# A change to a kernel

A Trainium2 kernel in raw Bass. Each change is traced through the code before it is run; then its result is given, and at the end why.

## The inputs

From the reference program:

~~~python
D_MODEL = 1024
BATCH = 1
SEQ = 128
DEPTH = 4
DEC_BATCH = 1
DEC_SEQ = 256
PAST_LEN = 128
GRID_W = 64
N_MIXERS = 3
N_ATTN_LAYERS = (DEPTH + 2) // 3
N_POOL_LAYERS = (DEPTH + 1) // 3
N_RET_LAYERS = DEPTH // 3
HEAD_DIM = 128
N_HEADS = D_MODEL // HEAD_DIM
N_KV_HEADS = 2
Q_BLOCK = 128
ROPE_THETA = 10000.0
POOL_WINDOWS = (2, 4, 8, 16)
POOL_GROUP = D_MODEL // 4
RET_HEADS = 8
RET_DK = D_MODEL // RET_HEADS
RET_DV = 2 * RET_DK
RET_CHUNK = 128
N_GROUPS = 4
EXPERTS_PER_GROUP = 4
N_EXPERTS = N_GROUPS * EXPERTS_PER_GROUP
D_EXPERT = 256
TOP_K_IN_GROUP = 2
EPS = 1e-6
kernel_name = 'hybrid_diffusion_trunk_step'
~~~

The reference program's inputs, by name, type and shape:

~~~text
x_prompt: float32 [1, 128, 1024]
x_sample: float32 [1, 256, 1024]
cache_k: float32 [1, 2, 128, 2, 128]
cache_v: float32 [1, 2, 128, 2, 128]
state_ret: float32 [1, 1, 2, 8, 128, 256]
c: float32 [1, 1024]
c_ctx: float32 [1024]
norm1: float32 [4, 1024]
norm2: float32 [4, 1024]
w_ada: float32 [4, 1024, 6144]
b_ada: float32 [4, 6144]
attn_w_qkv: float32 [2, 1024, 1536]
attn_q_norm: float32 [2, 128]
attn_k_norm: float32 [2, 128]
attn_w_o: float32 [2, 1024, 1024]
pool_w: float32 [1, 4, 256, 256]
pool_scale: float32 [1, 1024]
ret_w_in: float32 [1, 1024, 6144]
ret_decay_logit: float32 [1, 2, 8]
ret_norm: float32 [1, 2048]
ret_w_out: float32 [1, 2048, 1024]
moe_w_router_g: float32 [4, 1024, 4]
moe_b_router_g: float32 [4, 4]
moe_w_router_e: float32 [4, 1024, 16]
moe_b_router_e: float32 [4, 16]
moe_w_gate: float32 [4, 16, 1024, 256]
moe_w_up: float32 [4, 16, 1024, 256]
moe_w_down: float32 [4, 16, 256, 1024]
norm_f: float32 [1024]
~~~

## The kernel

This version passes the check below. Parts that the changes do not touch are left out, as marked.

~~~python
from contextlib import ExitStack
import numpy as np
D = 1024
KD = D // 128
SEQ, DEC, PAST = 128, 256, 128
TILES = (SEQ + DEC) // 128
T = TILES * 128
COND = (0, 1, 1)
DEPTH = 4
HEADS, KV, HD = 8, 2, 128
NQKV = (HEADS + 2 * KV) * HD
NQK = HEADS + KV
RH, RK, RV = 8, 128, 256
GROUPS, PER = 4, 4
EXPERTS = GROUPS * PER
FE = 256
CAP = 64
SLOTS = 2 * CAP
PAIRS = EXPERTS // 2
SUB = 32
ROWS = PAIRS + 1
QUADS = 6
UNITS = 4 * QUADS
# ... lines 24 to 30 stand in the diff
PW = PAD + SEQ + PAD + PAD + DEC + PAD
POFF = (PAD, 3 * PAD + SEQ, 3 * PAD + SEQ + 128)
WINDOWS = (2, 4, 8, 16)
def shape_constants():
    p = np.arange(128, dtype=np.float32)
    ident = np.eye(128, dtype=np.float32)
    tri = (p[:, None] < p[None, :]).astype(np.float32)
    iota = np.broadcast_to(p, (128, 128))
    sel = (p[:, None] % 32 == np.arange(2)[None, :]).astype(np.float32)
# ... lines 40 to 46 left out
    first = np.broadcast_to(CAP + SUB * np.arange(UNITS, dtype=np.float32), (128, UNITS))
    slot0 = CAP * np.arange(EXPERTS, dtype=np.float32)
    past0 = EXPERTS * CAP - CAP - slot0
    base = np.concatenate([ident, tri, iota, sel, tie, caps, halfpow, quad, steps, lower, first,
# ... lines 51 to 70 left out
def expert_layouts(inputs):
    both = np.stack([np.asarray(inputs["moe_w_" + n]) for n in ("gate", "up")], axis=2)
    both = both.reshape(DEPTH, EXPERTS, 2, 128, 2, KD // 2, FE).transpose(4, 0, 1, 3, 2, 5, 6)
    down = np.asarray(inputs["moe_w_down"]).reshape(DEPTH, EXPERTS, 2, 128, D).transpose(0, 1, 3, 2, 4)
    return {"gate_up_halves": np.ascontiguousarray(both).reshape(2, DEPTH, EXPERTS, 128, KD * FE),
            "down_rows": np.ascontiguousarray(down).reshape(DEPTH, EXPERTS, 128, 2 * D)}
def build_trunk(nc, A, O, depth=DEPTH):
# ... lines 78 to 81 left out
    ds = bass.ds
    PE, V, S, G = nc.tensor, nc.vector, nc.scalar, nc.gpsimd
    size = lambda shape: 4 * int(np.prod(shape))
    top = [-(-nc.sbuf_base // 64) * 64]
    def place(name, shape, dt=F, at=None):
        off = top[0] if at is None else at
        if at is None:
# ... lines 89 to 92 left out
    x = keep("x", [TILES, D])
    ring_at = top[0]
    panel = [keep(f"panel{i}", [KD, 512]) for i in range(4)]
    gu_ring = [place(f"gate_up_weights{i}", [2, 2, KD // 2, FE], at=ring_at + i * size([KD, 512]))[0] for i in range(4)]
    dn_at = top[0]
    dn_ring = [keep(f"down_weights{i}", [2, D]) for i in range(4)]
    dn2_at = dn_at + 2 * size([2, D])
    ada_ring = panel[2:4] + [place("ada_panel_third", [KD, 512], at=dn_at)[0]]
    gate_at = top[0]
    gate_bc = keep("mixer_gate", [2, D])
    tmp_at = top[0]
    tmp = keep("residual_term", [2, 512])
    mraw = keep("ada_raw", [DEPTH, 48, 2])
# ... lines 106 to 109 left out
    cond = keep("cond_columns", [KD, 62])
# ... lines 111 to 113 left out
    mpan = keep("ada_panel_rows", [WIDE])
# ... lines 115 to 155 left out
    (rqkv, rg, rkd, rqf, rqb, rST, rs0, rs1, rso, rof, kret), _ = region(
        ("ret_qkv_sb", [TILES, 512]), ("ret_gate", [TILES, RV]), ("ret_k_decayed", [4, RK]),
        ("ret_q_fwd", [2, 128]), ("ret_q_bwd", [2, 128]), ("ret_scoresT", [TILES, 128]),
        ("ret_state_in", [2, RV]), ("ret_state_mid", [2, RV]), ("ret_state_out", [2, RV]),
        ("ret_o", [TILES, RV]), ("k_ret_sb", [6 * 128 + 2]), start=mix0)
# ... lines 161 to 182 left out
    ident, tri, iota = kb[:, 0:128], kb[:, 128:256], kb[:, 256:384]
    sel = kb[:, 384:386]
# ... lines 185 to 193 left out
    biasT = vT[:, 96:288]
    ps = [nc.alloc_psum_tensor(f"bank{i}", [128, 512], F) for i in range(8)]
    sems = {}
    def sem(name):
        if name not in sems:
            sems[name] = nc.alloc_semaphore(name)
        return sems[name]
    panels = [("ada", 0, 0), ("ada", 0, 1)]
    in_retention = lambda l: l == 2
    FIRST_ADA = 4
    STATIC_ADA = 3 * WIDE_P
    WOVEN = STATIC_ADA - 5
    STACKS = ((0, FIRST_ADA), (FIRST_ADA, WIDE_P), (WIDE_P, 2 * WIDE_P), (2 * WIDE_P, WOVEN), (WOVEN, STATIC_ADA))
# ... lines 207 to 224 left out
    LATE = [i for i in range(4) if i != first_panel["mix", 1] % 2]
    def released(s):
        kind, l, i = panels[s]
        if kind == "ada":
            return sem("ada_product"), l * WIDE_P + i + 1
# ... lines 230 to 248 left out
        CREDIT.update(ret_in_sb=1, ret_gate_sb=1, ret_yT_sb=1, ret_O_ps=1, state_stored=16)
# ... lines 250 to 253 left out
    def atleast(eng, name, n):
        eng.wait_ge(sem(name), n + CREDIT.get(name, 0))
# ... lines 256 to 271 left out
    def load_panel(sp, s, src_of, i=0, per=0):
        dst = panel[s % 2]
# ... lines 274 to 276 left out
    def panel_source(kind, l, i):
        a = l // 3
        if kind == "ada":
            width = WIDE if l < 3 else ADA_N
            return lambda d: [(d[:, :, 0:width], ada_w[l, :, :, ds(i * width, width)])]
# ... lines 282 to 291 left out
    def ret_qkv_source(h):
        return lambda d: [(d[:, :, 0:RK], rin_w[0, :, :, ds(h * RK, RK)]),
                          (d[:, :, RK:2 * RK], rin_w[0, :, :, ds(h * RK + RH * RK, RK)]),
                          (d[:, :, 2 * RK:512], rin_w[0, :, :, ds(h * RV + 2 * RH * RK, RV)])]
    def ret_gate_source(h):
        return lambda d: [(d[:, :, 0:RV], rin_w[0, :, :, ds(h * RV + 2 * RH * RK + RH * RV, RV)])]
    def at_e(w, l, e):
        return w[l, e] if isinstance(e, int) else w[l, ds(e, 1)].rearrange("o p c -> (o p) c")
# ... lines 300 to 304 left out
    def load_down(sp, l, e, slot, landed):
        sp.dma_start(dn_ring[slot][:], at_e(dn_w, l, e).rearrange("p (c n) -> p c n", n=D)).then_inc(sem(landed), 16)
    def load_row(sp, l, q, e0, e1, ready=(None, None)):
        for half in range(2):
            for s, e in enumerate((e0, e1)):
                if half == 0 and ready[s] is not None:
# ... lines 311 to 316 left out
    def _(sp):
        def load_ada(idx):
            l, i = divmod(idx, WIDE_P)
            d, a = panel_source("ada", l, i)(panel[idx] if idx < 2 else ada_ring[(idx - 2) % 3])[0]
            if idx >= 5:
                sp.wait_ge(sem("ada_product"), idx - 2)
            sp.dma_start(d, a).then_inc(sem(f"panel_landed{idx}" if idx < 2 else f"ada_landed{(idx - 2) % 3}"), 48)
        def load_late(idx):
            j = (idx - 2) % 3
            d, a = panel_source("ada", 2, idx - 2 * WIDE_P)(panel[LATE[j]])[0]
            if idx >= WOVEN + 3:
                sp.wait_ge(sem("ada_product"), idx - 2)
            sp.dma_start(d, a).then_inc(sem(f"ada_landed{j}"), 48)
        def load_gates(l):
            sp.wait_ge(sem("gate_rows_stored"), 16 * (l - 1))
            for into, v, name in ((gate_bc, 0, "mixer_gate_landed"), (moe_gate, 1, "moe_gate_landed")):
                sp.dma_start(into[:], gate_rows[v:v + 1].broadcast_to([128, 2, D])).then_inc(sem(name), 16)
        def load_next(s):
            sp.wait_ge(*released(s - 2))
# ... lines 336 to 342 stand in the diff
        sp.dma_start(kb[:], A["k_base"]).then_inc(sem("const_landed"), 16)
        load_ada(0)
        load_ada(1)
# ... lines 346 to 349 left out
        f = first_panel["mix", 0]
# ... lines 351 to 361 left out
        for l in range(depth):
            f = first_panel["mix", l]
# ... lines 364 to 373 left out
            if l % 3 == 2:
                for j in range(2):
                    load_ret_ada(l + 1, j, j)
                load_gates(l)
                with sp.Fori(0, RH - 1) as h:
                    sp.wait_ge(sem("ret_qkv"), h + 1)
# ... lines 380 to 391 stand in the diff
            else:
                if l == 0:
                    free = {(idx - 2) % 3: idx + 1 for idx in range(WOVEN - 3, WOVEN)}
                    load_row(sp, l, 0, 0, 1, ((sem("ada_product"), free[0]), (sem("ada_product"), free[1])))
                    sp.wait_ge(sem("ada_product"), free[2])
                    load_row_down(sp, l, 0, 0, 1)
                elif l == 1:
                    for idx in range(WOVEN, STATIC_ADA):
                        load_late(idx)
                    last_late = {LATE[(idx - 2) % 3]: idx + 1 for idx in range(STATIC_ADA - 3, STATIC_ADA)}
                    load_row(sp, l, 0, 0, 1, tuple((sem("ada_product"), last_late[s]) for s in GU_OF[0]))
# ... lines 403 to 410 left out
            load_row(sp, l, 1, 2, 3, tuple(released(last[s]) if s in last else (sem("ada_product"), STATIC_ADA)
# ... lines 412 to 467 left out
        atleast(sp, "state_stored", 16 * RH)
# ... lines 469 to 478 left out
    def pe_broadcast(bank, v, c, half):
        for q in range(4):
            last = PE.matmul(ps[bank][:, q * 128:(q + 1) * 128],
                             mods[:, v * KD + 4 * half + q, c:c + 1].broadcast_to([128, 128]), ident,
                             start=True, stop=True)
        return last
    def pe_gate_bc(pe, n, v, banks):
# ... lines 486 to 503 stand in the diff
            pe.wait_ge(sem(f"panel_landed{idx}"), 48)
        else:
            pe.wait_ge(sem(f"ada_landed{(idx - 2) % 3}"), 48 * ((idx - 2) // 3 + 1))
        src = panel[idx] if idx < 2 else ada_ring[(idx - 2) % 3] if idx < WOVEN else panel[LATE[(idx - 2) % 3]]
        i, (lo, hi) = [(i, s) for i, s in enumerate(STACKS) if s[0] <= idx < s[1]][0]
        at = 30 - 2 * (idx - lo)
        if idx == lo and i:
            atleast(pe, "ada_mod", i)
        for kk in range(2):
            for g in range(4):
                last = PE.matmul(ps[7][32 * g:32 * g + 32, :], cond[:, 2 * g + kk, at:at + 32], src[:, 2 * g + kk, :],
                                 start=idx == lo and kk == 0, stop=idx == hi - 1 and kk == 1)
        last.then_inc(sem("ada_product"), 1)
    def pe_static_columns(pe, i):
        atleast(pe, "ada_evac", i + 1)
        for c in range(WIDE // 128):
            last = PE.matmul(ps[7][:, 32 * c:32 * c + 32], mpan[:, c * 128:(c + 1) * 128], quad, start=True, stop=True)
        last.then_inc(sem("ada_col"), 1)
    def pe_project(pe, s, t, nk, lhs, bank):
        for k in range(nk):
            last = PE.matmul(ps[bank][:], lhs(k, t), panel[s % 2][:, k, :], start=k == 0, stop=k == nk - 1)
        last.then_inc(sem("proj_done"), 1)
    def pe_attention(pe, l):
        f, a = first_panel["mix", l], l // 3
        def turn(heads, banks):
            for h in heads:
# ... lines 530 to 533 left out
                for t in range(TILES):
                    last = PE.transpose(b[:, t * 128:(t + 1) * 128], qkv[:, t, h * HD:(h + 1) * HD], ident)
                if h >= HEADS:
                    last = PE.transpose(b[:, 384:512], ckv[:, 0, (h - HEADS) * HD:(h - HEADS + 1) * HD], ident)
# ... lines 538 to 632 left out
    def pe_pool(pe, l):
        f = first_panel["mix", l]
# ... lines 635 to 642 left out
        for idx in range(WOVEN, STATIC_ADA):
            pe_static_product(pe, idx)
        for half in range(2):
# ... lines 646 to 650 left out
            for t in range(TILES):
                for g in range(2):
                    for c in range(2):
                        q = 2 * (2 * half + g) + c
                        last = PE.matmul(ps[3 * half + t][:, g * 256:(g + 1) * 256],
                                         uT[:, q, POFF[t]:POFF[t] + 128], panel[f % 2][:, q, 0:256],
                                         start=c == 0, stop=c == 1)
                last.then_inc(sem("proj_done"), 1)
# ... lines 659 to 695 stand in the diff
                PE.transpose(ps[5][:, t * 128:(t + 1) * 128], rq[:, t, :], ident)
# ... lines 697 to 703 stand in the diff
                                 rqT[:, t * 128:(t + 1) * 128], start=True, stop=True)
            last.then_inc(sem("ret_S_ps"), 1)
            pe.wait_ge(sem("ret_kd"), h + 1)
            for n, t in enumerate((0, 0, 1, 2)):
# ... lines 708 to 714 stand in the diff
            PE.matmul(ps[7][:, 0:256], rST[:, 0, :], rv[:, 0, :], start=True, stop=True)
            PE.matmul(ps[7][:, 256:512], rST[:, 1, :], rv[:, 1, :], start=True, stop=False)
            PE.matmul(ps[7][:, 256:512], rqf[:, 0, :], rs0[:, 0, :], start=False, stop=False)
            PE.matmul(ps[7][:, 256:512], rqb[:, 0, :], rs1[:, 1, :], start=False, stop=True)
            pe.wait_ge(sem("ret_state_out"), h + 1)
# ... lines 720 to 740 stand in the diff
            for t in range(TILES):
                if (half, part, t) == (1, 1, 2):
                    pe_turn(pe, 2 * l + 1, 0)
                for k in range(8):
                    src = (yTe, yTo)[k % 2]
                    last = PE.matmul(ps[3 * half + t][:], src[:, 4 * part + k // 2, t * 128:(t + 1) * 128],
                                     panel[s % 2][:, k, :], start=part == 0 and k == 0,
                                     stop=part == 1 and k == 7)
                if part == 1:
                    last.then_inc(sem("proj_done"), 1)
            if part == 0:
                last.then_inc(sem("rout_part"), 1)
# ... lines 753 to 764 stand in the diff
        def logits(t):
            pe_hT(pe, n, t)
            for k in range(KD):
# ... lines 768 to 776 left out
        for t in range(TILES):
            for half in range(2):
                for k in range(4):
                    last = PE.transpose(ps[2 * t + half][:, k * 128:(k + 1) * 128],
                                        hT[:, 4 * half + k, t * 128:(t + 1) * 128], ident)
# ... lines 782 to 784 left out
        first = asg[:, 0:1, :].broadcast_to([128, 4, EXPERTS])
        PE.matmul(ps[6][:, 128:144], tri, asg[:, 0, :], start=True, stop=True)
        PE.matmul(ps[6][:, 144:208], ones[:], first, start=True, stop=False)
# ... lines 788 to 796 left out
    def pe_gathered_T(pe, signal):
        for k in range(KD):
            last = PE.transpose(ps[k // 4][:, (k % 4) * 128:(k % 4) * 128 + 128],
                                hgt[:].rearrange("p (c k) -> p k c", k=KD)[:, k, :], ident)
# ... lines 801 to 807 left out
    def pe_act_T(pe, signal):
        for c in range(2):
            last = PE.transpose(ps[3][:, c * 128:c * 128 + 128], act[:, c * 128:(c + 1) * 128], ident)
# ... lines 811 to 829 left out
    def pe_table_T():
        for t in range(TILES):
            last = PE.transpose(ps[4][:, t * 128:(t + 1) * 128], weighted[:, t, :], ident)
# ... lines 833 to 915 left out
    def _(pe):
        pe.wait_ge(sem("vec_landed"), 32)
        pe.wait_ge(sem("const_landed"), 16)
        for a in range(3):
            last = PE.transpose(ps[0][:, a * 96:(a + 1) * 96], vecs[0:96, a, :], ident[0:96, 0:96])
# ... lines 921 to 946 left out
        for half in range(2):
            for q in range(4):
                last = PE.matmul(ps[6 + half][:, q * 128:(q + 1) * 128],
                                 vT[:, 72 + 4 * half + q:73 + 4 * half + q].broadcast_to([128, 128]), ident,
# ... lines 951 to 959 left out
    def _(dve):
        step = Order(dve, "dve_step")
        def finish_mods(l, which):
            for v in which:
                out, raw = mods[:, v * KD:(v + 1) * KD, :], mraw[:, l, v * KD:(v + 1) * KD, :]
                if v in (1, 4):
                    gain = vT[:, (0 if v == 1 else 32) + l * KD:(0 if v == 1 else 32) + (l + 1) * KD]
                    last = V.scalar_tensor_tensor(out, raw, 1.0, gain.unsqueeze(2).broadcast_to([128, KD, 2]), ALU.add, ALU.mult)
                elif v == 2 and l % 3 == 1:
                    last = V.tensor_tensor(out, raw, vT[:, 64:72].unsqueeze(2).broadcast_to([128, KD, 2]), ALU.mult)
# ... lines 970 to 973 left out
        def collect(i):
            lo, hi = STACKS[i]
# ... lines 976 to 978 left out
            atleast(dve, "ada_col", i + 1)
            V.tensor_tensor(mraw[:, l, q, :].rearrange("p (n c) o -> p n c o", c=4),
                            ps[7][:, 0:128].rearrange("p (c n o) -> p n c o", c=4, o=2)[:, 0:n],
# ... lines 982 to 992 stand in the diff
        def diagonal(n, t):
            dve.wait_ge(sem("rstd"), TILES * n + t + 1)
            V.tensor_scalar(diag[:, t, :], ident, rstd[:, t:t + 1], None, ALU.mult).then_inc(sem("diag"), 1)
# ... lines 996 to 1005 left out
        def residual(l):
# ... lines 1007 to 1014 left out
            for m in range(2 * TILES):
# ... lines 1016 to 1019 left out
                elif l:
# ... lines 1021 to 1039 left out
        def attention(l):
# ... lines 1041 to 1045 left out
            for i, (h0, h1) in enumerate(((0, 4), (4, 8), (8, NQK))):
# ... lines 1047 to 1057 left out
                for t in range(TILES):
                    qk3 = qkv[:, t, o].rearrange("p (h d) -> p h d", d=HD)
                    step(V.tensor_tensor(qk3, qk3, rs[:, h0:h1, t:t + 1].broadcast_to([128, nh, HD]), ALU.mult))
                    last = V.tensor_tensor(qk3, qk3, gqk[:, h0 // HEADS, :].unsqueeze(1).broadcast_to([128, nh, HD]), ALU.mult)
# ... lines 1062 to 1079 left out
            def maxima(h):
# ... lines 1081 to 1083 left out
                for u, src in enumerate(units):
                    last = V.tensor_reduce(mx[:, h % 2, u:u + 1], src, AX.X, ALU.max)
# ... lines 1086 to 1103 left out
        def pool(l):
# ... lines 1105 to 1108 left out
            for g, win in enumerate(WINDOWS):
                src = hp[:, 2 * g:2 * g + 2, :]
                bufs, m, lo, hi = (win_a, win_b), 1, 0, PW
                while m < win:
# ... lines 1113 to 1115 left out
                    step(V.tensor_tensor(dst[:, :, lo:hi], src[:, :, lo - a:hi - a], src[:, :, lo + b:hi + b], ALU.add))
                    src, bufs, m = dst, bufs[::-1], 2 * m
                dst = bufs[0][:]
                step(V.tensor_tensor(dst[:, :, PAD:PW - PAD], src[:, :, PAD:PW - PAD],
# ... lines 1120 to 1123 left out
        def decay_tables():
# ... lines 1125 to 1141 left out
            for h in range(RH):
                dve.wait_ge(sem("mask_exp"), 2 * h + 2)
                step(V.tensor_tensor(rMT[:, h, :], rMT[:, h, :], kret[:, 128:256], ALU.mult))
                step(V.tensor_tensor(rof[:, h % 2, 0:128], rof[:, h % 2, 0:128], kret[:, 384:512], ALU.mult))
                V.tensor_tensor(rMT[:, h, :], rMT[:, h, :], rof[:, h % 2, 0:128], ALU.add).then_inc(sem("mask_done"), 1)
        def retention(l):
# ... lines 1148 to 1153 stand in the diff
                V.tensor_copy(rqkv[:, 1, :], ps[1][:]).then_inc(sem("ret_in_sb"), 1)
                atleast(dve, "ret_in_sb", 3 * h + 3)
                for n, (t, d) in enumerate(((0, 0), (0, 1), (1, 0), (2, 1))):
                    last = V.tensor_scalar(rkd[:, n, :], rk[:, t, :], rsm[:, ds(112 + 8 * d + h, 1)], float(RK) ** -0.5,
# ... lines 1158 to 1161 left out
                V.tensor_tensor(rqf[:].rearrange("p t i -> p t i"), ps[5][:, 128:T].rearrange("p (t i) -> p t i", t=2),
                                rdf[:, ds(h, 1), :].broadcast_to([128, 2, 128]), ALU.mult).then_inc(sem("ret_T_sb"), 1)
                V.tensor_tensor(rqb[:], ps[5][:, 128:T].rearrange("p (t i) -> p t i", t=2),
                                rdb[:, ds(h, 1), :].broadcast_to([128, 2, 128]), ALU.mult).then_inc(sem("ret_T_sb"), 1)
                dve.wait_ge(sem("ret_S_ps"), h + 1)
                V.tensor_tensor(rST[:], ps[7][:, 0:T].rearrange("p (t i) -> p t i", t=TILES),
                                rMT[:, ds(h, 1), :].broadcast_to([128, TILES, 128]), ALU.mult).then_inc(sem("ret_S_sb"), 1)
                dve.wait_ge(sem("ret_U_ps"), h + 1)
                dve.wait_ge(sem("state_in"), 16 * h + 16)
# ... lines 1171 to 1177 stand in the diff
                for t in range(TILES):
                    last = V.bn_stats(bst[:, 6 * t:6 * t + 6], outs[t])
                step(last)
                atleast(dve, "ret_gate_sb", h + 1)
                V.tensor_tensor(rg[:], rg[:], rnorm[:, ds(h, 1), :].broadcast_to([128, TILES, RV]), ALU.mult)
# ... lines 1183 to 1186 left out
                    .then_inc(sem("ret_var"), 1)
                dve.wait_ge(sem("ret_rstd"), h + 1)
                for t in range(TILES):
# ... lines 1190 to 1197 stand in the diff
            step(V.tensor_tensor(scratch, scratch, tie.unsqueeze(1).broadcast_to([128, TILES, 4]), ALU.mult))
            step(V.tensor_reduce(scol, scratch, AX.X, ALU.max))
            step(V.tensor_tensor(out, scratch, b(scol), ALU.is_equal))
        scol = rt[:, 424:427]
        def route(l):
# ... lines 1203 to 1209 left out
            b4 = lambda a: a.unsqueeze(2).broadcast_to([128, TILES, 4])
# ... lines 1211 to 1216 left out
            for t in range(TILES):
                last = V.tensor_tensor(prod[:, t], lg[:, t, 4:20].rearrange("p (g e) -> p g e", g=4),
                                       ohg[:, t, :].unsqueeze(2).broadcast_to([128, 4, 4]), ALU.mult)
# ... lines 1220 to 1230 left out
            for t in range(TILES):
                last = V.tensor_tensor(asg[:, t, :].rearrange("p (g e) -> p g e", g=4),
                                       ohg[:, t, :].unsqueeze(2).broadcast_to([128, 4, 4]),
                                       les2[:, t, :].unsqueeze(1).broadcast_to([128, 4, 4]), ALU.mult)
# ... lines 1235 to 1239 left out
            elif l % 3 == 2:
                atleast(dve, "state_stored", 16 * RH)
# ... lines 1242 to 1247 left out
        def units(l):
            nov, incl = rt[:, 144:160], rt[:, 160:176]
            over, nx, ids, first = rt[:, 560:565], rt[:, 566:567], rt[:, 428:428 + UNITS], rt[:, 600:600 + UNITS]
            b = lambda a: a.unsqueeze(1).broadcast_to([128, UNITS, EXPERTS])
            numbers = iota[:, 0:UNITS].unsqueeze(2).broadcast_to([128, UNITS, EXPERTS])
            past = lpart[:, 0:EXPERTS * STEPS].rearrange("p (e k) -> p e k", e=EXPERTS)
            step(V.tensor_tensor(past, counted[:, 48:64].unsqueeze(2).broadcast_to([128, EXPERTS, STEPS]),
                                 steps.unsqueeze(1).broadcast_to([128, EXPERTS, STEPS]), ALU.is_gt))
            step(V.tensor_reduce(nov, past, AX.X, ALU.add))
            sums = lpart[:, 0:EXPERTS * EXPERTS].rearrange("p (a b) -> p a b", a=EXPERTS)
            step(V.tensor_tensor(sums, lower, nov.unsqueeze(1).broadcast_to([128, EXPERTS, EXPERTS]), ALU.mult))
# ... lines 1259 to 1284 left out
        def unit_prompts():
            first, bound = rt[:, 600:600 + UNITS], rt[:, 428:428 + UNITS]
# ... lines 1287 to 1297 left out
        def unit_ranks(t):
            first = rt[:, 600:600 + UNITS]
# ... lines 1300 to 1423 left out
        def more(n, p):
# ... lines 1425 to 1429 left out
            for i in range(4):
                o = slice(SUB * i, SUB * i + SUB)
                V.tensor_tensor(latent[o, ROWS:ROWS + 1], in_sub[o, :], bound[o, ds(4 + 4 * p + i, 1)], ALU.is_ge)                    .then_inc(sem("o_step"), 1)
# ... lines 1433 to 1482 left out
        V.memset(cond[:], 0.0)
# ... lines 1484 to 1489 left out
        for l in range(depth):
# ... lines 1491 to 1497 left out
            elif l % 3 == 1:
# ... lines 1499 to 1516 left out
            for q in range(ROWS):
# ... lines 1518 to 1525 left out
                elif q == 1:
                    token_slots(l)
                    token_gates()
                elif q <= TILES + 1:
                    unit_ranks(q - 2)
# ... lines 1531 to 1537 stand in the diff
    @block.scalar
    def _(act_e):
        e = act_e
        step = Order(e, "act_step")
        def square(n, t):
            if n == 0:
                e.wait_ge(sem("x_landed"), 32)
            elif n % 2 == 0:
                e.wait_ge(sem("moe_added"), TILES * (n // 2 - 1) + t + 1)
            elif t < 2:
# ... lines 1548 to 1550 left out
            squares = sqx[:] if n % 2 == 0 else \
                (kT.rearrange("p g s -> p (g s)"), hp[:, 0:4].rearrange("p k s -> p (k s)"),
                 rqkv[:, 0:2].rearrange("p t n -> p (t n)"))[n // 2 % 3][:, 0:D]
# ... lines 1554 to 1566 left out
        def norm(l, sub):
# ... lines 1568 to 1570 left out
            for what, t in order:
                if what == "e":
                    evacuate(l, sub, t)
                elif n:
                    square(n, t)
        def gate(n, banks):
            into = (gate_bc, moe_gate)[n % 2]
            for c in range(2):
                for half in range(2):
# ... lines 1580 to 1589 stand in the diff
            S.activation(mpan[:], ps[7][:], ACT.Copy).then_inc(sem("ada_evac"), 1)
        def attention(l):
            a = l // 3
# ... lines 1593 to 1597 left out
            def panel_rows(i):
                for t in range(TILES):
                    e.wait_ge(sem("proj_done"), prj_base[l] + 3 * i + t + 1)
                    S.activation(qkv[:, t, i * 512:(i + 1) * 512], ps[(0, 4, 0)[i] + t][:], ACT.Copy).then_inc(sem("qkv_sb"), 1)
# ... lines 1602 to 1609 left out
            for h in range(NQK):
# ... lines 1611 to 1615 left out
                if h < HEADS:
                    S.activation(qT[:, h, :], b[:, 0:T], ACT.Copy).then_inc(sem("qkT_sb"), 1)
                else:
                    S.activation(kT[:, h - HEADS, 0:128], b[:, 0:128], ACT.Copy)
                    S.activation(kT[:, h - HEADS, 128:256], b[:, 384:512], ACT.Copy)
                    S.activation(kT[:, h - HEADS, 256:512], b[:, 128:384], ACT.Copy).then_inc(sem("qkT_sb"), 1)
# ... lines 1622 to 1625 left out
            def soft(h):
# ... lines 1627 to 1631 left out
                for u, (src, lo, hi) in enumerate(units):
                    S.activation(prob[:, h % 2, lo:hi], src, ACT.Exp, bias=stat[:, 6 + 3 * (h % 2) + u:7 + 3 * (h % 2) + u],
                                 scale=float(HD) ** -0.5, accum_out=stat[:, 12 + 3 * (h % 2) + u:13 + 3 * (h % 2) + u])\
                        .then_inc(sem("prob"), 1)
            def probs_T(h):
# ... lines 1637 to 1640 left out
                S.activation(probT[:, h % 2, 0:512], ps[4][:], ACT.Copy).then_inc(sem("probT_sb"), 1)
                e.wait_ge(sem("probT_ps"), 2 * n + 2)
                S.activation(probT[:, h % 2, 512:896], ps[5][:, 0:384], ACT.Copy).then_inc(sem("probT_sb"), 1)
# ... lines 1644 to 1646 left out
            for h in range(HEADS):
# ... lines 1648 to 1652 left out
                S.activation(oT[:, h, :], ps[6][:, 0:T], ACT.Copy).then_inc(sem("oT_sb"), 1)
# ... lines 1654 to 1657 left out
        def retention(l):
            kr = A["k_ret"]
            e.dma_start(kret[:], kr).then_inc(sem("ret_const"), 16)
            e.dma_start(rsm[:, 0:16], A["ret_decay_logit"].rearrange("l a h -> l (a h)").broadcast_to([128, 16])).then_inc(sem("ret_const"), 16)
            e.dma_start(rnorm[:].rearrange("p h v -> p (h v)"), A["ret_norm"].broadcast_to([128, RH * RV])).then_inc(sem("ret_const"), 16)
# ... lines 1663 to 1666 left out
            for h in range(RH):
                if h >= 2:
                    e.wait_ge(sem("mask_done"), h - 1)
                S.activation(rMT[:, h, :], kret[:, 0:128], ACT.Exp, scale=lgc(0, h)).then_inc(sem("mask_exp"), 1)
                S.activation(rof[:, h % 2, 0:128], kret[:, 256:384], ACT.Exp, scale=lgc(1, h)).then_inc(sem("mask_exp"), 1)
                S.activation(rdf[:, h, :], kret[:, 512:640], ACT.Exp, scale=lgc(0, h))
                S.activation(rdb[:, h, :], kret[:, 640:768], ACT.Exp, scale=lgc(1, h))
            S.activation(rsm[:, 112:120], rsm[:, 96:104], ACT.Exp, scale=kret[:, 768:769])
            S.activation(rsm[:, 120:128], rsm[:, 104:112], ACT.Exp, scale=kret[:, 769:770])
            S.activation(rsm[:, 128:144], rsm[:, 96:112], ACT.Exp, scale=128.0).then_inc(sem("mask_exp"), 1)
            st_in, st_out = A["state_ret"], O["new_state_ret"]
            e.wait_ge(sem("mask_done"), RH)
            with e.Fori(0, RH) as h:
                atleast(e, "ret_O_ps", h)
                e.dma_start(rs0[:], st_in[0, 0, :, ds(h, 1)].rearrange("a o k v -> k (a o) v")).then_inc(sem("state_in"), 16)
                e.wait_ge(sem("ret_qkv"), h + 1)
                for t in (0, 2):
# ... lines 1684 to 1703 stand in the diff
            for m in range(2 * TILES):
                t, half = divmod(m, 2)
                e.wait_ge(sem("h_tokens"), 2 * TILES * l + m + 1)
                S.activation(hhi[:, t, half * 512:half * 512 + 512], ps[m][:], ACT.Copy).then_inc(sem("h_hi"), 1)
            e.wait_ge(sem("route_exp_in"), l + 1)
            S.activation(rt[:, 385:400], rt[:, 370:385], ACT.Exp).then_inc(sem("route_exp"), 1)
        def row_gathered(l, q):
# ... lines 1711 to 1714 left out
            S.activation(hgt[:, 0:512], ps[0][:], ACT.Copy).then_inc(sem("row_hgt_act"), 1)
        def row_turned(l, q):
# ... lines 1717 to 1720 left out
            S.activation(hg[:, q % 2, 0:4, :], ps[0][:].rearrange("p (k s) -> p k s", k=4), ACT.Copy).then_inc(sem("row_hg_act"), 1)
        def row(l, q, passes):
# ... lines 1723 to 1726 left out
            S.activation(silu[:], ps[2][:, 0:FE], ACT.Silu).then_inc(sem("row_silu"), 1)
            if q < PAIRS:
                row_gathered(l, q + 1)
            else:
                e.wait_ge(sem("unit_PT"), l + 1)
                if 1 <= l < depth - 1:
                    S.activation(mpan[0:KD, :], ps[5][0:KD, :], ACT.Copy)
                S.activation(lpart[:], ps[4][:, 0:T], ACT.Copy).then_inc(sem("unit_PT_sb"), 1)
# ... lines 1735 to 1739 left out
            S.activation(actT[:], ps[3][:, 0:256].rearrange("p (c s) -> p c s", c=2), ACT.Copy).then_inc(sem("row_actT_sb"), 1)
            if q == PAIRS:
                if 1 <= l < depth - 1:
                    e.wait_ge(sem("unit_PT_sb"), l + 1)
                    e.dma_start(gate_rows.rearrange("v c (k f) -> k (v c) f", f=128), mpan[0:KD, :].rearrange("p (g f) -> p g f", f=128))\
# ... lines 1745 to 1749 left out
        def more(n, p):
            atleast(e, "o_gather", 2 * n + 2)
            S.activation(hgt[:, 0:512], ps[0][:], ACT.Copy)
            S.activation(hgt[:, 512:1024], ps[1][:], ACT.Copy).then_inc(sem("o_copied"), 1)
            atleast(e, "o_hT", n + 1)
            S.activation(hg[:, 1, 0:4, :], ps[0][:].rearrange("p (k s) -> p k s", k=4), ACT.Copy)
            S.activation(hg[:, 1, 4:8, :], ps[1][:].rearrange("p (k s) -> p k s", k=4), ACT.Copy).then_inc(sem("o_copied"), 1)
            atleast(e, "o_gateup", n + 1)
            S.activation(silu[:], ps[2][:, 0:FE], ACT.Silu).then_inc(sem("o_copied"), 1)
            atleast(e, "o_actT", n + 1)
            S.activation(actT[:], ps[3][:, 0:256].rearrange("p (c s) -> p c s", c=2), ACT.Copy).then_inc(sem("o_copied"), 1)
            atleast(e, "o_PT", n + 1)
            S.activation(hgt[:, 0:T], ps[4][:, 0:T], ACT.Copy).then_inc(sem("o_copied"), 1)
        e.wait_ge(sem("vT_sb"), 1)
        S.activation(cond[:, :, 30], vT[:, 80:88], ACT.Silu)
        S.activation(cond[:, :, 31], vT[:, 88:96], ACT.Silu).then_inc(sem("cond_ready"), 1)
# ... lines 1766 to 1874 left out
~~~

## The check

Each version is built for the chip and then run in the instruction-level simulator with its race detector on. The run must end, and the outputs must be finite and agree with the reference within bounds. A version can fail by a data race, a semaphore race, a deadlock, NaN or inf, wrong values, a read of memory that it has not written, or a refusal by the build. The simulator fills memory that was never written with NaN and refuses most reads of bytes that still belong to an earlier tile. The race detector takes semaphore waits and drains, with what follows from them, as order. Queue order serves between TensorE's matmuls and transposes, except in the row-tile case below; on another engine it does not order a compute instruction's write after an earlier compute instruction's read, whatever the distance. It also counts as data races, when nothing orders them, two engines on one PSUM bank and 32-partition quadrant, reads included; two matmuls from different row tiles of one tiling mode into one bank and quadrant; and two Pool instructions in which different Q7 cores both read or both write the same 16 partitions, the cores being counted from each operand's start partition. A wait on an engine's compute instruction covers its earlier compute instructions. Most reads of SBUF or PSUM bytes last written under another tensor's name are refused, padding included.

## Change 1, to the kernel above

~~~diff
--- before.py
+++ after.py
@@ -24,7 +24,7 @@
 STEPS = (T - CAP + SUB - 1) // SUB
 EPS = 1e-6
 ADA_N = 384
-ADA_P = 6 * D // ADA_N
+ADA_H = ADA_N // 2
 WIDE = 512
 WIDE_P = 6 * D // WIDE
 PAD = 8
@@ -336,7 +336,7 @@
             load_panel(sp, s, panel_source(*panels[s]))
         def load_ret_ada(l, j, i):
             d, a = panel_source("ada", l, i)(panel[2 + j])[0]
-            sp.dma_start(d, a).then_inc(sem(f"ret_ada_landed{j}"), 48)
+            sp.dma_start(d, a).then_inc(sem("ret_ada_landed"), 48)
         sp.dma_start(vecs[0:96, 0, :], A["vectors"]).then_inc(sem("vec_landed"), 16)
         sp.dma_start(vecs[0:96, 1:3, :], A["b_ada"].rearrange("l (c n) -> (l c) n", n=128)
                      .rearrange("(a r) n -> r a n", a=2)).then_inc(sem("vec_landed"), 16)
@@ -380,12 +380,12 @@
                     load_panel(sp, f, ret_qkv_source(h + 1))
                     sp.wait_ge(sem("ret_gate"), h + 1)
                     load_panel(sp, f + 1, ret_gate_source(h + 1))
+                    sp.wait_ge(sem("ada_product"), STATIC_ADA + h + 1)
                     for j in range(2):
-                        sp.wait_ge(sem("ada_product"), STATIC_ADA + 2 * h + j + 1)
                         load_ret_ada(l + 1, j, 2 * h + j + 2)
                 for s in range(f + 2 * RH, f + n):
                     load_next(s)
-                sp.wait_ge(sem("ada_product"), STATIC_ADA + ADA_P)
+                sp.wait_ge(sem("ada_product"), STATIC_ADA + RH)
                 load_row(sp, l, 0, 0, 1)
                 sp.wait_ge(sem("ret_y"), RH)
                 load_row_down(sp, l, 0, 0, 1)
@@ -486,18 +486,23 @@
         for c in range(2):
             for half in range(2):
                 pe_broadcast(banks[2 * c + half], v, c, half).then_inc(sem("gate_ps"), 1)
-    def pe_ada_product(pe, r, src):
-        atleast(pe, "ada_evac", len(STACKS) + r)
-        atleast(pe, "ada_mod", len(STACKS) + r)
-        for kk in range(2):
+    ada_pile = ps[4][:, 0:ADA_H]
+    cond_at = kret[:, 0:KD * 32].rearrange("p (k w) -> p k w", k=KD)
+    def pe_ret_product(pe, ks, last_head):
+        for k in ks:
             for g in range(4):
-                last = PE.matmul(ps[4][32 * g:32 * g + 32, 0:ADA_N], cond[:, 2 * g + kk, 30:62],
-                                 src[:, 2 * g + kk, 0:ADA_N], start=kk == 0, stop=kk == 1)
-        last.then_inc(sem("ada_product"), 1)
-    def pe_ada_columns(pe, r):
-        atleast(pe, "ada_evac", len(STACKS) + r + 1)
-        for c in range(ADA_N // 128):
-            last = PE.matmul(ps[4][:, ADA_N + 2 * c:ADA_N + 2 * c + 2], mpan[:, c * 128:(c + 1) * 128], sel, start=True, stop=True)
+                last = PE.matmul(ada_pile[32 * g:32 * g + 32, :], cond_at[:, k, :],
+                                 panel[2 + g // 2][:, k, (g % 2) * ADA_H:(g % 2 + 1) * ADA_H],
+                                 start=False, stop=last_head and k == KD - 1)
+        return last
+    def pe_ret_columns(pe):
+        atleast(pe, "ada_evac", len(STACKS) + 1)
+        rows = ident.rearrange("p (a b r) -> p b a r", a=2, b=2)
+        for b in range(2):
+            PE.matmul(ps[7][:, 64 * b:64 * b + 32], mpan[:, 64 * b:64 * b + 128], rows[:, b, :, 0:2 * RH], start=True, stop=True)
+        for b in range(2):
+            last = PE.matmul(ps[7][64 * b:64 * b + 64, 32:64], mpan[:, 128 * (1 - b):128 * (1 - b) + 64], rows[:, b, :, 0:2 * RH],
+                             start=True, stop=True)
         last.then_inc(sem("ada_col"), 1)
     def pe_static_product(pe, idx):
         if idx < 2:
@@ -659,37 +664,26 @@
         pe_turn(pe, 2 * l + 1, 0)
     def pe_retention(pe, l):
         f = first_panel["mix", l]
-        def ada_steps(h):
-            def product(j):
-                atleast(pe, "ret_gate_sb", h + 1)
-                pe.wait_ge(sem(f"ret_ada_landed{j}"), 48 * h + 48)
-                pe_ada_product(pe, 2 * h + j, panel[2 + j])
-            return product, lambda j: pe_ada_columns(pe, 2 * h + j)
-        def project_qkv(h, between=None):
+        def project_qkv(h, first=False):
             panel_landed(pe, f, h, 2)
             atleast(pe, "ret_in_sb", 3 * h)
             for t in range(TILES):
-                if between is None:
+                if first:
                     pe_hT(pe, 2 * l, t)
-                elif t == 1:
-                    between()
                 for k in range(KD):
                     last = PE.matmul(ps[t][:], hT[:, k, t * 128:(t + 1) * 128], panel[f % 2][:, k, :],
                                      start=k == 0, stop=k == KD - 1)
             last.then_inc(sem("ret_qkv"), 1)
-        def project_gate(h, ada=None):
+        def project_gate(h):
             panel_landed(pe, f + 1, h, 2)
             atleast(pe, "ret_gate_sb", h)
-            if ada is not None:
-                atleast(pe, "ada_mod", ada)
             for t in range(TILES):
                 for k in range(KD):
-                    last = PE.matmul(ps[3 + t // 2][:, (t % 2) * 256:(t % 2) * 256 + 256],
+                    last = PE.matmul(ps[(3, 3, 7)[t]][:, (t % 2) * 256:(t % 2) * 256 + 256],
                                      hT[:, k, t * 128:(t + 1) * 128], panel[(f + 1) % 2][:, k, 0:256],
                                      start=k == 0, stop=k == KD - 1)
             last.then_inc(sem("ret_gate"), 1)
-        def mix(h):
-            product, columns = ada_steps(h)
+        def mix(h, last_head=False):
             atleast(pe, "ret_in_sb", 3 * h + 3)
             atleast(pe, "ret_yT_sb", 2 * h)
             for t in range(TILES):
@@ -697,7 +691,9 @@
             for t in range(TILES):
                 last = PE.transpose(ps[6][:, t * 128:(t + 1) * 128], rk[:, t, :], ident)
             last.then_inc(sem("ret_T_ps"), 1)
-            product(0)
+            pe.wait_ge(sem("ret_ada_landed"), 96 * h + 96)
+            pe.wait_ge(sem("ret_cond"), h + 1)
+            pe_ret_product(pe, range(4), last_head)
             pe.wait_ge(sem("ret_T_sb"), 4 * h + 4)
             for t in range(TILES):
                 last = PE.matmul(ps[7][:, t * 128:(t + 1) * 128], rkT[:, t * 128:(t + 1) * 128],
@@ -708,7 +704,7 @@
                 last = PE.matmul(ps[5 + n // 2][:, (n % 2) * 256:(n % 2) * 256 + 256], rkd[:, n, :], rv[:, t, :],
                                  start=True, stop=True)
             last.then_inc(sem("ret_U_ps"), 1)
-            columns(0)
+            pe_ret_product(pe, range(4, KD), last_head).then_inc(sem("ada_product"), 1)
             pe.wait_ge(sem("ret_S_sb"), h + 1)
             pe.wait_ge(sem("ret_mid"), h + 1)
             pe.wait_ge(sem("state_in"), 16 * h + 16)
@@ -720,21 +716,21 @@
             PE.matmul(ps[5][:, 0:256], rST[:, 2, :], rv[:, 2, :], start=True, stop=False)
             PE.matmul(ps[5][:, 0:256], rqf[:, 1, :], rs1[:, 0, :], start=False, stop=False)
             PE.matmul(ps[5][:, 0:256], rqb[:, 1, :], rs0[:, 1, :], start=False, stop=True).then_inc(sem("ret_O_ps"), 1)
-            product(1)
         def turn_y(h):
             pe.wait_ge(sem("ret_y"), h + 1)
             for c in range(2):
                 for t in range(TILES):
                     last = PE.transpose(ps[6 - c][:, t * 128:(t + 1) * 128], rof[:, t, c * 128:(c + 1) * 128], ident)
                 last.then_inc(sem("ret_yT_ps"), 1)
-        project_qkv(0)
+        project_qkv(0, True)
+        PE.matmul(ada_pile.rearrange("p (k w) -> p k w", k=KD), ident, cond[:, :, 0:ADA_H // KD], start=True, stop=False)
         project_gate(0)
         with pe.Fori(0, RH - 1) as h:
             mix(h)
-            project_qkv(h + 1, lambda: ada_steps(h)[1](1))
+            project_qkv(h + 1)
             turn_y(h)
-            project_gate(h + 1, len(STACKS) + 2 * h + 2)
-        mix(RH - 1)
+            project_gate(h + 1)
+        mix(RH - 1, True)
         def output(half, part):
             s = f + 2 * RH + 2 * half + part
             panel_landed(pe, s)
@@ -753,12 +749,12 @@
         atleast(pe, "ret_in_sb", 3 * RH)
         atleast(pe, "ret_yT_sb", 2 * (RH - 1))
         output(0, 0)
-        ada_steps(RH - 1)[1](1)
         turn_y(RH - 1)
         atleast(pe, "ret_yT_sb", 2 * RH)
         output(0, 1)
-        atleast(pe, "ada_mod", len(STACKS) + ADA_P)
+        pe_ret_columns(pe)
         output(1, 0)
+        atleast(pe, "ada_mod", len(STACKS) + 1)
         output(1, 1)
     def pe_route(pe, l):
         n = 2 * l + 1
@@ -982,11 +978,16 @@
                             biasT[:, b].rearrange("p (n c) -> p n c", c=4).unsqueeze(3).broadcast_to([128, n, 4, 2]), ALU.add)\
                 .then_inc(sem("ada_mod"), 1)
             atleast(dve, "ada_mod", i + 1)
-        def ada_mod(l, p):
-            atleast(dve, "ada_col", len(STACKS) + p + 1)
-            V.tensor_tensor(mraw[:, l, ds(3 * p, 3), :], ps[4][:, ADA_N:ADA_N + 6].rearrange("q (c o) -> q c o", c=3),
-                            biasT[:, ds(l * 48 + 3 * p, 3)].unsqueeze(2).broadcast_to([128, 3, 2]), ALU.add)\
-                .then_inc(sem("ada_mod"), 1)
+        def collect_pile(l):
+            i = len(STACKS)
+            atleast(dve, "ada_col", i + 1)
+            for j in range(3):
+                last = V.tensor_tensor(mraw[:, l].rearrange("p (h a j) o -> p j a h o", a=2, j=3)[:, j],
+                                       ps[7][:, 32 * j:32 * j + 32].rearrange("p (a h o) -> p a h o", a=2, o=2),
+                                       biasT[:, 48 * l:48 * l + 48].rearrange("p (h a j) -> p j a h", a=2, j=3)[:, j]
+                                       .unsqueeze(3).broadcast_to([128, 2, RH, 2]), ALU.add)
+            last.then_inc(sem("ada_mod"), 1)
+            atleast(dve, "ada_mod", i + 1)
         def mean_square(n, t):
             dve.wait_ge(sem("ssq"), TILES * n + t + 1)
             V.tensor_scalar(msq[:, t:t + 1], ssq[:, t:t + 1], 1.0 / D, EPS, ALU.mult, ALU.add).then_inc(sem("msq"), 1)
@@ -1148,6 +1149,7 @@
             decay_tables()
             dve.wait_ge(sem("mask_exp"), 2 * RH + 1)
             dve.wait_ge(sem("mask_done"), RH)
+            V.tensor_copy(cond_at, cond[:, :, 30:62]).then_inc(sem("ret_cond"), 1)
             with dve.Fori(0, RH) as h:
                 step.enter(h, 5)
                 dve.wait_ge(sem("ret_qkv"), h + 1)
@@ -1171,7 +1173,6 @@
                 V.scalar_tensor_tensor(rs1[:, 0, :], rs0[:, 0, :], rsm[:, ds(128 + h, 1)], ps[6][:, 0:256], ALU.mult, ALU.add)
                 V.scalar_tensor_tensor(rs1[:, 1, :], rs0[:, 1, :], rsm[:, ds(136 + h, 1)], ps[6][:, 256:512], ALU.mult, ALU.add)\
                     .then_inc(sem("ret_mid"), 1)
-                ada_mod(l + 1, 2 * h)
                 atleast(dve, "ret_O_ps", h + 1)
                 outs = (ps[7][:, 0:256], ps[7][:, 256:512], ps[5][:, 0:256])
                 bst, agg = rsm[:, 144:162], rsm[:, 164:170]
@@ -1190,8 +1191,10 @@
                     step(V.tensor_scalar(rof[:, t, :], outs[t], agg[:, 2 * t:2 * t + 1], rsm[:, 176 + t:177 + t],
                                          ALU.subtract, ALU.mult))
                 V.tensor_tensor(rof[:], rof[:], rg[:], ALU.mult).then_inc(sem("ret_y"), 1)
-                ada_mod(l + 1, 2 * h + 1)
+                dve.wait_ge(sem("ada_product"), STATIC_ADA + h + 1)
+                V.tensor_copy(cond_at, cond[:, :, ds(28 - 2 * h, 32)]).then_inc(sem("ret_cond"), 1)
             step.leave(RH)
+            collect_pile(l + 1)
         def pick(out, vals, mx, scratch):
             b = lambda a: a.unsqueeze(2).broadcast_to([128, TILES, 4])
             step(V.tensor_tensor(scratch, vals, b(mx), ALU.is_equal))
@@ -1531,7 +1534,7 @@
                 elif q == TILES + 2:
                     unit_prompts()
                 elif q == PAIRS - 1 and l + 1 < depth:
-                    atleast(dve, "ada_mod", (3, 5, len(STACKS) + ADA_P)[l])
+                    atleast(dve, "ada_mod", (3, 5, len(STACKS) + 1)[l])
                     finish_mods(l + 1, range(6))
             more_quads(dve, more, passes, l)
             tail(l)
@@ -1580,10 +1583,9 @@
                     e.wait_ge(sem("gate_ps"), 4 * n + 2 * c + half + 1)
                     S.activation(into[:, c, half * 512:half * 512 + 512], ps[banks[2 * c + half]][:], ACT.Copy)\
                         .then_inc(sem("gate_bc"), 1)
-        def ada_copy(r):
-            e.wait_ge(sem("ada_product"), STATIC_ADA + r + 1)
-            atleast(e, "ada_col", len(STACKS) + r)
-            S.activation(mpan[:, 0:ADA_N], ps[4][:, 0:ADA_N], ACT.Copy).then_inc(sem("ada_evac"), 1)
+        def pile_copy():
+            e.wait_ge(sem("ada_product"), STATIC_ADA + RH)
+            S.activation(mpan[:, 0:ADA_H], ada_pile, ACT.Copy).then_inc(sem("ada_evac"), 1)
         def stack_copy(i):
             e.wait_ge(sem("ada_product"), STACKS[i][1])
             atleast(e, "ada_col", i)
@@ -1684,20 +1686,19 @@
                     S.activation(rqkv[:, t, :], ps[t][:], ACT.Copy).then_inc(sem("ret_in_sb"), 1)
                 e.wait_ge(sem("ret_gate"), h + 1)
                 S.activation(rg[:, 0:2, :], ps[3][:].rearrange("p (t v) -> p t v", t=2), ACT.Silu)
-                S.activation(rg[:, 2, :], ps[4][:, 0:256], ACT.Silu).then_inc(sem("ret_gate_sb"), 1)
+                S.activation(rg[:, 2, :], ps[7][:, 0:256], ACT.Silu).then_inc(sem("ret_gate_sb"), 1)
                 e.wait_ge(sem("ret_T_ps"), h + 1)
                 S.activation(rkT[:], ps[6][:, 0:T], ACT.Copy).then_inc(sem("ret_T_sb"), 1)
-                ada_copy(2 * h)
                 e.wait_ge(sem("ret_U_ps"), h + 1)
                 atleast(e, "state_stored", 16 * h)
                 S.activation(rso[:], ps[5][:].rearrange("p (a v) -> p a v", a=2), ACT.Copy).then_inc(sem("ret_state_out"), 1)
                 e.wait_ge(sem("ret_state_out"), h + 1)
                 e.dma_start(st_out[0, 0, :, ds(h, 1)].rearrange("a o k v -> k (a o) v"), rso[:]).then_inc(sem("state_stored"), 16)
-                ada_copy(2 * h + 1)
                 for c in range(2):
                     e.wait_ge(sem("ret_yT_ps"), 2 * h + c + 1)
                     S.activation((yTe, yTo)[c][:, ds(h, 1), :].rearrange("p o t -> p (o t)"), ps[6 - c][:, 0:T], ACT.Copy)\
                         .then_inc(sem("ret_yT_sb"), 1)
+            pile_copy()
         def route(l):
             if l % 3 == 2:
                 atleast(e, "state_stored", 16 * RH)
~~~

### Trace

1. Hunks in order.
 - Constants: `ADA_P` goes, `ADA_H = 192` comes.
 - SP: the two `ret_ada_landed{j}` semaphores become one. The reload of panels 2 and 3 waits `STATIC_ADA + h + 1`, and the later row load waits `STATIC_ADA + RH`.
 - PE helpers: a pile in `ps[4][:, 0:192]` collects over all eight heads, with stationary columns from `cond_at` (in `kret[:, 0:256]`). `pe_ret_columns` writes `ps[7][:, 0:96]`.
 - PE retention: gate tile 2 moves from bank 4 to bank 7. A seed matmul is added. Two half-products replace `product` and `columns`. The old `ret_gate_sb`, `ada_evac` and `ada_mod` waits go.
 - DVE: `collect_pile` replaces `ada_mod`, `ret_cond` copies are added, and the `finish_mods` wait becomes 6.
 - ACT: `pile_copy` replaces the two `ada_copy` calls per head, and Silu of tile 2 reads bank 7.

2. Shared DMA semaphore. Can a wait pass with one panel missing? Each load adds 48. PE waits `96 * h + 96`, which is 96, 192, ..., 768. The next pair is issued only after `ada_product` reaches STATIC+h+1, and PE signals that after its 96h+96 wait. At most one pair is in flight, and its full sum is required, so no partial mixture meets the wait. The same signal frees panels 2 and 3, since it rides on the k=7 matmul.

3. `cond_at` lies over `kret[:, 0:256]`. Who still reads kret? ACT reads it in the exponent tables, ending with the increment that makes `mask_exp` 2*RH+1; DVE reads `kret[:, 128:256]` up to `mask_done`. DVE waits for both before the first copy. The name stays kret, so no foreign-name read arises. The ACT writes of cond columns 30 and 31 precede the awaited `mask_exp`. Whether another tensor shares these bytes rests on left-out placement lines. The printed region list gives `k_ret_sb` its own entry, 770 wide.

4. `ret_cond` by hand. The initial copy takes columns 30:62, count 1; PE head 0 waits 1. At the end of head h, DVE waits `ada_product` STATIC+h+1, so PE has finished reading, then copies from `28 - 2 * h`, count h+2. Head 1 starts at 28, putting the conditions at columns 2 and 3; head 4 starts at 22, columns 8 and 9; head 7 starts at 16, columns 14 and 15. The final copy starts at 14 and ends at 46, inside 62. PE issues the product inside `mix(h)` before the O matmuls, while DVE waits for it after O, so there is no cycle.

5. Pile accumulation. The seed uses `ident` against `cond[:, :, 0:24]`, which the memset made zero and only columns 30 and 31 later change. Its 8*24=192 columns cover the pile on all four quadrants with start=True. The Trainium skill's PSUM page says a write without `first_mm` adds where the bit is set, and that a start elsewhere in the bank on the same quadrant would clear it. Printed writers inside the loop use banks 0–2, 3, 7, 5 and 6, so bank 4 is the pile's alone. All products have K=128, hence one row tile.

6. Is bank 4 free at the seed, which sits before the gate's waits? `project_qkv(0, True)` calls `pe_hT` for t=0..2 and reads hT straight after, so each evacuation must be awaited there. hT depends on `rstd` and `diag` of layer 2, computed after `moe_added` for each tile, behind layer 1's ACT and DVE work. The body of `pe_hT` is left out. The same chain covers bank 7 for the earlier gate write in head 0.

7. Bank 7 with the gate. Does head h's gate tile survive until Silu reads it, now that product's `ret_gate_sb` wait is gone? The next bank 7 writer is the S matmul, behind `ret_T_sb` 4h+4. That total includes ACT's `rkT` copy, issued after both Silus; a wait on an engine's compute instruction covers its earlier compute instructions. So Silu is done. In the other direction, `project_gate(h + 1)` overwrites O after `turn_y(h)`, which waits `ret_y` h+1, after DVE's last read of `outs`. That closes both sides.

8. Other orders the removed waits might have carried.
 - Bank 5: DVE reads O tile 2 before `ret_y`; ACT's `rso` copy is behind `ret_state_out`, which PE waits for.
 - Bank 6: DVE's state read is behind `ret_mid`, awaited before O.
 - rg: ACT rewrites it after `ret_gate` h+2, behind `turn_y(h)` and `ret_y`.
 - rof: DVE rewrites it after `ret_O_ps` of the next head, which follows `turn_y(h)` on PE.
 - rs0: its DMA waits `ret_O_ps`.
 - `bst` and `agg`: O of head h+1 follows PE's `ret_y` wait, so the rewrites come after the old reads.

9. Tail counts. `len(STACKS)` is 5. `pile_copy` brings `ada_evac` to 6; `pe_ret_columns` waits 6 and brings `ada_col` to 6; `collect_pile` brings `ada_mod` to 6, which `finish_mods` waits for at l=2. ACT reaches `pile_copy` after the yT copies of head 7, which need `turn_y(RH - 1)`, issued before `pe_ret_columns`. No stage waits on a later one. Output (1,0) writes banks 3, 4 and 5: bank 4 is behind `ada_evac`, bank 5 behind `ret_yT_sb`. Bank 7 is released by `ada_mod` before output (1,1) and its `pe_turn`.

10. `mpan`. Its earlier readers are PE's static columns, before the products on PE's queue, and the layer 1 gate-row DMA. SP waited `gate_rows_stored` in `load_gates(2)` before the in-loop ada loads, whose landing PE awaited. So `pile_copy` follows both. The column slices are 0:128, 64:192, 128:192 and 0:64, all within the 192 written.

11. Values. With g=2a+b, pile row 64a+32b+2h+o, column c, holds ada column 768h+384a+192b+c.
 - b=0, c=0..127 is chunk 6h+3a, into columns 0:32, j=0.
 - b=1, c=64..191 starts at 256, chunk 6h+3a+2, into 64:96, j=2.
 - The middle chunk takes b=0, c=128..191 on partitions 0–63 and b=1, c=0..63 on 64–127, into 32:64, j=1.

 The rhs order (a, r=2h+o) matches `p (a h o)`; `mraw` as `(h a j)` gives 6h+3a+j. The bias uses the same split. Rows 2h+o of unused positions receive only zeros.

12. Legality. Output starts 0, 32, 64 and 96 fit column tiles, M is 32, 64 or 128, and fp32 columns stay under 512. The collect operands have one partition and three free dims, with one PSUM input. A 3-D moving operand into a 2-D output has a precedent in `first`. The slice `ds(28 - 2 * h, 32)` uses a negative coefficient; no printed line shows one, and no page forbids it. Nothing printed still names `ADA_P`.

13. Weighing. The riskiest new access is gate tile 2 in bank 7; `pe.wait_ge(sem("ret_T_sb"), 4 * h + 4)` and `turn_y`'s `ret_y` wait close it. The remaining doubt lies in left-out placement and the builder's handling of the descending offset. No fault was found, so the version is expected to pass.

Verdict before the run: it passes the check (chance of passing: 83 in 100).

### Result

The version passed the check. It also gave the right result on a Trainium2 chip.

## Why change 1 passed

A near version failed with a data race:

~~~text
PsumBankConflict: PSUM bank conflict (core 0): Activation READ(bank4) and the earlier PE WRITE(bank4) both use PSUM bank 4, partitions 0-31, and nothing orders them: the earlier instruction is PE instruction #1860 and engine Activation is only synchronized with PE instructions through #1859.
Prior Instruction I-5582 :  PE Matmult wait:S[ret_cond]>=1 out=[dt.float32@bank4_set+256:[[512, 128], [1, 192]]] in=[dt.float32@ret_o_122_set+512:[[768, 128], [1, 192]], dt.float32@const_base_67_set:[[783, 128], [1, 128]]] start_tensor_calc=True stop_tensor_calc=False tile_size=(128, 128) tile_position=(0, 0) 
[cut]
~~~

From that version to this one (the hunks that bear on the fault; 3 others are left out):

~~~diff
--- before.py
+++ after.py
@@ -487,11 +487,12 @@
             for half in range(2):
                 pe_broadcast(banks[2 * c + half], v, c, half).then_inc(sem("gate_ps"), 1)
-    ada_pile = ps[4][:, 256:256 + ADA_H]
+    ada_pile = ps[4][:, 0:ADA_H]
     cond_at = kret[:, 0:KD * 32].rearrange("p (k w) -> p k w", k=KD)
-    def pe_ret_product(pe, ks):
+    def pe_ret_product(pe, ks, last_head):
         for k in ks:
             for g in range(4):
                 last = PE.matmul(ada_pile[32 * g:32 * g + 32, :], cond_at[:, k, :],
-                                 panel[2 + g // 2][:, k, (g % 2) * ADA_H:(g % 2 + 1) * ADA_H], start=False, stop=False)
+                                 panel[2 + g // 2][:, k, (g % 2) * ADA_H:(g % 2 + 1) * ADA_H],
+                                 start=False, stop=last_head and k == KD - 1)
         return last
     def pe_ret_columns(pe):
@@ -679,9 +680,9 @@
             for t in range(TILES):
                 for k in range(KD):
-                    last = PE.matmul(ps[3 + t // 2][:, (t % 2) * 256:(t % 2) * 256 + 256],
+                    last = PE.matmul(ps[(3, 3, 7)[t]][:, (t % 2) * 256:(t % 2) * 256 + 256],
                                      hT[:, k, t * 128:(t + 1) * 128], panel[(f + 1) % 2][:, k, 0:256],
                                      start=k == 0, stop=k == KD - 1)
             last.then_inc(sem("ret_gate"), 1)
-        def mix(h):
+        def mix(h, last_head=False):
             atleast(pe, "ret_in_sb", 3 * h + 3)
             atleast(pe, "ret_yT_sb", 2 * h)
@@ -691,8 +692,7 @@
                 last = PE.transpose(ps[6][:, t * 128:(t + 1) * 128], rk[:, t, :], ident)
             last.then_inc(sem("ret_T_ps"), 1)
-            atleast(pe, "ret_gate_sb", h + 1)
             pe.wait_ge(sem("ret_ada_landed"), 96 * h + 96)
             pe.wait_ge(sem("ret_cond"), h + 1)
-            pe_ret_product(pe, range(4))
+            pe_ret_product(pe, range(4), last_head)
             pe.wait_ge(sem("ret_T_sb"), 4 * h + 4)
             for t in range(TILES):
@@ -724,7 +724,6 @@
                 last.then_inc(sem("ret_yT_ps"), 1)
         project_qkv(0, True)
+        PE.matmul(ada_pile.rearrange("p (k w) -> p k w", k=KD), ident, cond[:, :, 0:ADA_H // KD], start=True, stop=False)
         project_gate(0)
-        pe.wait_ge(sem("ret_cond"), 1)
-        PE.matmul(ada_pile, ident, rof[:, 2, 0:ADA_H], start=True, stop=False)
         with pe.Fori(0, RH - 1) as h:
             mix(h)
@@ -1689,5 +1687,5 @@
                 e.wait_ge(sem("ret_gate"), h + 1)
                 S.activation(rg[:, 0:2, :], ps[3][:].rearrange("p (t v) -> p t v", t=2), ACT.Silu)
-                S.activation(rg[:, 2, :], ps[4][:, 0:256], ACT.Silu).then_inc(sem("ret_gate_sb"), 1)
+                S.activation(rg[:, 2, :], ps[7][:, 0:256], ACT.Silu).then_inc(sem("ret_gate_sb"), 1)
                 e.wait_ge(sem("ret_T_ps"), h + 1)
                 S.activation(rkT[:], ps[6][:, 0:T], ACT.Copy).then_inc(sem("ret_T_sb"), 1)
~~~

Bank 4 is the place most easily broken: the pile accumulates there across all eight heads while ACT runs beside PE. The near version also put gate tile 2 there: `ps[3 + t // 2]` sent it to columns 0:256, and the pile began at 256. After `project_gate(0)` it issued the seed `PE.matmul(ada_pile, ident, rof[:, 2, 0:ADA_H], ...)` behind a `ret_cond` wait only.

The message names that seed as PE #1860 (`wait:S[ret_cond]>=1`, 192 columns, `ret_o` operand). ACT was synchronized only through #1859, likely the matmul raising `ret_gate`. ACT's read is likely the Silu of `ps[4][:, 0:256]`. Disjoint columns do not help. By the message and the Trainium skill's PSUM page, two engines on one bank and quadrant need an order.

Here `ps[(3, 3, 7)[t]]` and Silu's `ps[7][:, 0:256]` take the gate out of bank 4. ACT's printed read of the pile is `pile_copy`, behind `STATIC_ADA + RH`. In bank 7 the S matmul waits `ret_T_sb` 4h+4, after both Silus, and the next gate waits for `ret_y` through `turn_y(h)`.

Sharing had a second danger, not run: by the same page, the next gate's `start=k == 0` would clear the pile's written bits.

The trace in hindsight. The forecast was right. Step 5 decided it by finding bank 4 "the pile's alone", with step 7 closing the gate's move to bank 7 and step 9 guarding bank 4's later reuse. Step 6 rested on the left-out body of `pe_hT`, and step 3 left the placement of `kret` to unprinted lines; the pass shows that neither fails in the checker. The pass also settles step 12's doubt: the build accepts `ds(28 - 2 * h, 32)`. The right result on a chip is shown by the separate chip run.

To carry over. When a matmul accumulation is kept open across loop trips in a PSUM bank, list every other engine's reads and writes of that bank and quadrant, disjoint columns included, and find the waits or drains that order each against the seed and the additions; and keep TensorE's other `start=True` matmuls out of that bank and quadrant, since by the same page they would clear the pile's written bits.
